# Gated-head and LRU mixer followed by a two-choice mixture-of-experts layer

A Trainium2 kernel in Tile, and a series of changes to it. Each change is traced through the code, then its result is given.

`program` interleaves `mixer_phase` and `out_phase` as generators and then runs `moe_phase`; the mixer's results pass through `y_dram` in four chunks of 512 tokens, and the router scatters each token's row and gate into two DRAM lists. `moe_phase` takes 32 experts in turn: it gathers 128 rows from `u2_dram`, transposes them on TensorE, splits them into high and low float32r parts, runs the gate, up and down matmuls, and scatters the result with an add into `z_dram`. Block 0 of each expert is unconditional; further rows run under `tc.If` in `more`, which uses `narrow` for a remainder of at most 64 rows in blocks 1 to 3. The last expert instead gathers its `z_dram` rows, finishes the layer norm and scatters to `out`, while all token rows are normalised in the `xz` tiles. Tile accesses give the semaphores, each tag has a fixed number of slots (two for "xgi"), and `keep_in_program_order` pins selected instructions.

## The kernel

This version passes the check below. Parts that the changes do not touch are left out, as marked.

~~~python
import math
import concourse.bass as bass
import concourse.tile as tile
from concourse import mybir
from concourse.masks import make_identity
F32 = mybir.dt.float32
F32R = mybir.dt.float32r
I32 = mybir.dt.int32
AF = mybir.ActivationFunctionType
ALU = mybir.AluOpType
PSUM = bass.MemoryType.PSUM
DRAM = bass.MemoryType.DRAM
P = 128
D = 1024
S = 2048
KD = D // P
NT = S // P
CH = 512
NCHUNK = S // CH
JC = CH // P
NH = 8
EPS = 1e-5
ALPHA = 2.0 ** 0.25
NE = 32
DFF = 512
BIG = 1e30
LROW = S // P * NE
OFF = 64
GC0 = math.sqrt(2.0 / math.pi)
GC1 = GC0 * 0.044715
SQRT_DH = math.sqrt(128.0)
def bc(ap, shape):
    return ap.to_broadcast(shape)
class Slots:
    def __init__(self):
        self.n = 0
        self.pieces = {}
    def at(self, d, f):
        self.pieces.setdefault(self.n + d, []).append(f)
    def within(self, q):
        for f in self.pieces.pop(self.n - 1 + q / 4, []):
            f()
    def end(self):
        n = self.n
        self.n += 1
        for f in self.pieces.pop(n, []):
            f()
    def drain(self):
        while self.pieces:
            for q in (1, 2, 3):
                self.within(q)
            self.end()
def mixer_phase(tc, A, cn, ps, slots, y_dram, rows_dram, dec_dram, mods_dram, early):
# ... lines 54 to 63 left out
    with es:
        kp = es.enter_context(tc.tile_pool(name="kp", bufs=1, reuse_waits="tile"))
        sp = es.enter_context(tc.tile_pool(name="sp", bufs=4, reuse_waits="tile"))
        xp = es.enter_context(tc.tile_pool(name="xp", bufs=4, reuse_waits="tile"))
        tp = es.enter_context(tc.tile_pool(name="tp", bufs=1, reuse_waits="tile"))
        right = es.enter_context(contextlib.ExitStack())
        up = right.enter_context(tc.tile_pool(name="up", bufs=2, side="right", reuse_waits="tile"))
        wp = right.enter_context(tc.tile_pool(name="wp", bufs=5, side="right", reuse_waits="tile"))
        top = es.enter_context(contextlib.ExitStack())
        lp = top.enter_context(tc.tile_pool(name="lp", bufs=1, reuse_waits="tile"))
        rp = top.enter_context(tc.tile_pool(name="rp", bufs=2, reuse_waits="tile"))
        def mm(*a, **k):
            tc.keep_in_program_order(nc.tensor.matmul(*a, **k))
        def tpose(o, i, idn=ident):
            tc.keep_in_program_order(nc.tensor.transpose(o, i, idn))
        def X(shape=(P, D)):
            return xp.tile(list(shape), F32, tag="x", name="x")
        def T(tag, bufs=1, shape=(P, CH), dt=F32):
            pool = lp if tag in ("wab", "xc", "g", "l1", "l2", "l3", "l4", "l5") else tp
            return pool.tile(list(shape), dt, tag=tag, name=tag, bufs=bufs)
        def pacc():
            return ps.tile([P, CH], F32, tag="acc", name="acc", bufs=3)
        def ptr():
            return ps.tile([P, CH], F32, tag="tr", name="tr", bufs=2)
# ... lines 88 to 110 left out
        def stats(x, keep=lambda op: op):
            st = sp.tile([P, 2, 6], F32, tag="st", name="st")
            for i in range(2):
                keep(nc.vector.bn_stats(st[:, i, :], x[i]))
            mv = sp.tile([P, 2], F32, tag="mv", name="mv")
            keep(nc.vector.bn_aggr(mv, st.rearrange("p a b -> p (a b)")))
            rs = sp.tile([P, 1], F32, tag="rs", name="rs")
# ... lines 118 to 120 left out
        def stats_s(x, step, s=None):
            if step == 0:
                st = sp.tile([P, 6], F32, tag="st", name="st0")
# ... lines 124 to 132 left out
            else:
                pin(nc.vector.tensor_add(rs, st[:, 3:4], st[:, 4:5]))
                pin(nc.vector.tensor_scalar(rs, rs, 1.0 / D, EPS, ALU.mult, ALU.add))
                nc.gpsimd.tensor_tensor(rs, rs, expm[:, 0:1], ALU.pow)
        def norm(x, s, keep=lambda op: op):
            for i in range(2):
                keep(nc.vector.tensor_scalar(x[i], x[i], s[0], s[1], s[2], ALU.mult))
        def norm_x(c):
            for x in zt[c]:
                norm(x, stats(x))
        load_x(0)
        colA = kp.tile([P, P], F32, name="colA")
        colB = kp.tile([P, P], F32, name="colB")
        def columns(st, col):
            t = ptr()
            tpose(t[:, :P], st, ident)
            pin(nc.vector.tensor_copy(col, t[:, :P]))
        columns(stA, colA)
        cc = kp.tile([P, KD], F32, name="cc")
        ch_ = sp.tile([P, KD], F32, tag="s8", name="ch_")
# ... lines 153 to 155 left out
        cwm = kp.tile([P, 64], F32, name="cwm")
        cbm = kp.tile([P, 16], F32, name="cbm")
        hbo = kp.tile([P, 8], F32, name="hbo")
        hbg = kp.tile([P, 16], F32, name="hbg")
        stB = T("o", 2)[:, 0:P]
        nc.gpsimd.memset(stB, 0.0)
        def load_cols():
            for lo, n, src in ((0, 32, A["b_in"][0, 0:4096]), (32, 16, A["b_in"][0, 4112:6160]),
                               (48, 16, A["b_conv_m"][0]), (64, 8, A["b_conv_r"][0]),
                               (72, 8, A["b_a"][0]), (80, 8, A["b_x"][0]),
                               (88, 8, A["mh_norm_g"][0]), (96, 8, A["lru_norm_g"][0])):
                pin(nc.sync.dma_start(stB[lo:lo + n], src.rearrange("(n p) -> n p", p=P)))
        def set_cols():
# ... lines 169 to 174 left out
            nc.vector.tensor_scalar(hbg, colB[:, 72:88], 0.5, None, ALU.mult)
        def log1p_exp_neg_abs(x, z, p, w, keep=lambda op: op):
            keep(nc.scalar.activation(z, x, AF.Abs))
            nc.scalar.activation(z, z, AF.Exp, scale=-1.0)
# ... lines 179 to 187 left out
        spz, sp2, sp4 = (kp.tile([P, 8], F32, name=n) for n in ("spz", "sp2", "sp4"))
        def softplus():
            lam = colA[:, 120:128]
            lp1 = sp.tile([P, 8], F32, tag="s8", name="lp1")
            lp2 = sp.tile([P, 8], F32, tag="s8", name="lp2")
# ... lines 193 to 197 left out
        cst = kp.tile([P, NH, 130], F32, name="cst")
        c4 = [None]
        hst = kp.tile([P, 8], F32, name="hst")
        halo = kp.tile([P, 24, 3], F32, name="halo")
# ... lines 202 to 204 left out
        for i in range(2):
            v_ = kp.tile([P, JC, 130], F32, name=f"vaug{i}")
            nc.gpsimd.memset(v_[:, :, 128:130], 1.0)
            vaug.append(v_)
        decb = kp.tile([P, 2, NH, JC], F32, name="decb")
        colsC = [kp.tile([P, JC, 24], F32, name=f"colsC{i}") for i in range(2)]
        gcar = kp.tile([NH, 1], F32, name="gcar")
        nc.gpsimd.memset(gcar, 0.0)
        bif = kp.tile([104, 1], F32, name="bif")
        nc.gpsimd.memset(bif, 0.0)
        stk = kp.tile([40, CH], F32, name="stk")
        nc.gpsimd.memset(stk, 0.0)
        ifw = kp.tile([P, KD, 104], F32R, name="ifw")
# ... lines 218 to 225 left out
        def split_if(wif):
            pin(nc.scalar.activation(ifw[:, :, 0:64], wif, AF.Copy))
            pin(nc.vector.tensor_sub(ifw[:, :, 64:104], wif[:, :, 0:40], ifw[:, :, 0:40].bitcast(F32)))
        uT = {}
        def emit_uT(c):
            uh = up.tile([P, KD, CH], F32R, tag="uh", name="uh")
            ul = up.tile([P, KD, CH], F32R, tag="ul", name="ul")
            uT[c] = (uh, ul)
            return [lambda k=k: emit_uT_k(c, (k,)) for k in range(KD)]
# ... lines 235 to 245 left out
        LRU, HEAD = (4112, 5136), (0, 1024, 2048, 3072)
# ... lines 247 to 251 left out
        def raw_w(i):
            raw = rp.tile([P, KD, P], F32, tag="raw", name="raw")
            return raw, nc.sync.dma_start(raw, w_in[:, seq[i]:seq[i] + P].rearrange("(k p) n -> p k n", p=P))
        def split_w(i, raw, keep=lambda op: op, eng=nc.vector):
            wh = wp.tile([P, KD, P], F32R, tag="wh", name="wh")
            wl = wp.tile([P, KD, P], F32R, tag="wl", name="wl")
# ... lines 258 to 262 left out
        def load_w():
            while wstate["free"] > 0 and wstate["next"] < len(seq):
                split_w(wstate["next"], raw_w(wstate["next"])[0])
        def passes(wh, wl, uh, ul):
            return ((wh, ul), (wh, uh), (wl, uh)) if wl else ((wh, ul), (wh, uh))
# ... lines 268 to 283 left out
        def end_slot():
            if not beforehand[0]:
                slots.end()
        def gates(c):
# ... lines 288 to 292 left out
            def g1():
# ... lines 294 to 296 left out
                i, f = (sp.tile([P, JC, NH], F32, tag=x_, name=x_, bufs=1) for x_ in ("gi", "gf"))
# ... lines 298 to 301 left out
                z, q, w = (sp.tile([P, JC, NH], F32, tag=x_, name=x_, bufs=1) for x_ in ("gz", "gq", "gw"))
# ... lines 303 to 305 left out
            def g2():
                pb = ptr()[:, 480:480 + JC * NH].rearrange("p (j n) -> p j n", n=NH)
                mm(pb, tri, r["lf"], start=True, stop=True)
                ab = sp.tile([P, JC, 40], F32, tag="ab", name="ab", bufs=1)
# ... lines 310 to 313 left out
            def g3():
# ... lines 315 to 321 left out
                mp = sp.tile([NH, JC], F32, tag="mp", name="mp")
# ... lines 323 to 335 left out
                dc = sp.tile([NH, JC], F32, tag="dc", name="dc")
# ... lines 337 to 345 left out
            def g4():
                t = ptr()[:, :JC * 40].rearrange("p (j n) -> p j n", n=40)
                for j in range(JC):
                    tpose(t[:, j, :], stk[:, j * P:(j + 1) * P], ident[:40, :40])
                nc.vector.tensor_copy(cc_[:, :, 8:16], t[:, :, 0:8])
                nc.vector.tensor_scalar(cc_[:, :, 16:24], t[:, :, 32:40], SQRT_DH, None, ALU.mult)
# ... lines 352 to 354 left out
        def conv(x, w0, w1, w2, w3, bias, tag):
            y = T(tag, 2)
            nc.gpsimd.tensor_scalar(y, x[:, 0:CH], w0, bias, ALU.mult, ALU.add)
            for s_, w in ((1, w1), (2, w2), (3, w3)):
                op = nc.vector.scalar_tensor_tensor(y, x[:, s_:s_ + CH], w, y, ALU.mult, ALU.add)
            tc.keep_in_program_order(op)
            return y
        def evac_halo(p, hi, bias):
            x = T("xx", 2, (P, CH + 4))
            nc.vector.tensor_copy(x[:, 0:3], halo[:, hi, :])
            nc.scalar.activation(x[:, 3:3 + CH], p, AF.Identity, bias=bias)
            nc.vector.tensor_copy(halo[:, hi, :], x[:, CH:CH + 3])
            return x
        def head(h, c, W):
# ... lines 369 to 404 left out
            def p0():
                t = ptr()
                for j in range(JC):
                    tpose(t[:, j * P:(j + 1) * P], v[:, j * P:(j + 1) * P])
                nc.scalar.activation(va[:, :, 0:P], t.rearrange("p (j e) -> p j e", e=P), AF.Copy)
# ... lines 410 to 422 left out
            def p1():
# ... lines 424 to 428 left out
                sc = ps.tile([P, CH], F32, tag="sc", name="sc", bufs=1)
# ... lines 430 to 433 left out
            def p2():
                for pr in range(JC // 2):
                    cu = ps.tile([P, 2, 130], F32, tag="pair", name="pair", bufs=2)
# ... lines 437 to 447 left out
            def p3():
                for pr in range(JC // 2):
                    nm_ = ps.tile([P, 2, 130], F32, tag="pair", name="pair", bufs=2)
# ... lines 451 to 457 left out
                    mv = sp.tile([P, 2, 2], F32, tag="mv2", name="mv2")
                    for jj in range(2):
                        st = sp.tile([P, 6], F32, tag="st1", name="st1")
                        nc.vector.bn_stats(st, nm_[:, jj, 0:P])
                        nc.vector.bn_aggr(mv[:, jj, :], st)
                    dd = sp.tile([P, 2], F32, tag="dd", name="dd")
# ... lines 464 to 485 left out
        def lru(b, c, W):
# ... lines 487 to 502 left out
            r = {}
            def whole():
                w = T("wab", 2, (P, 2, P))
                nc.sync.dma_start(w[:, 0, :], A["w_a"][0, b])
                nc.sync.dma_start(w[:, 1, :], A["w_x"][0, b])
                r["ab"] = ((w, xc),)
            def q0():
                raw = rp.tile([P, KD, P], F32, tag="raw", name="raw")[:, 0:2, :]
# ... lines 511 to 542 left out
            def q2():
# ... lines 544 to 547 left out
                ss = sp.tile([P, JC], F32, tag="ss", name="ss")
# ... lines 549 to 568 left out
        def ada_part(i):
            acc = X()
            was = {}
            def load(k):
                if k < KD:
                    was[k] = X()
                    nc.sync.dma_start(was[k], A["w_ada"][0, k * P:(k + 1) * P, (2 + i) * D:(3 + i) * D])
            def step(k):
                load(k + 2)
                wa = was.pop(k)
# ... lines 579 to 598 left out
        sh1 = kp.tile([P, KD], F32, name="sh1")
        sc1 = kp.tile([P, KD], F32, name="sc1")
        def load_ada(g):
            wa = up.tile([P, KD, CH], F32, tag="uh" if g % 2 else "ul", name="wa")
            for k in range(KD):
                src = A["w_ada"][0, k * P:(k + 1) * P, 0:2 * D].rearrange("p (s n) -> p s n", s=2)
                pin(nc.sync.dma_start(wa[:, k, :].rearrange("p (s n) -> p s n", s=2),
                                      src[:, :, 256 * g:256 * (g + 1)]))
            return wa
        def ada_sums(g, wa):
            a = T("cvq", 2)
            def step(k):
                if k == 0:
                    pin(nc.vector.tensor_scalar(a, wa[:, k, :], cc[:, k:k + 1], None, ALU.mult))
                else:
                    pin(nc.vector.scalar_tensor_tensor(a, wa[:, k, :], cc[:, k:k + 1], a, ALU.mult, ALU.add))
            return a, [lambda k=k: step(k) for k in range(KD)]
        def ada_cols(g, a):
# ... lines 617 to 619 left out
            pm = sp.tile([P, 4], F32, tag="pm", name="pm", bufs=2)
# ... lines 621 to 625 left out
        def parts(c, ks, todo):
            uh, ul = uT[c]
            for (wh, wl), m, p in todo:
                for k in ks:
                    ab = passes(wh, wl, uh, ul)
                    for n, (a, b) in enumerate(ab):
                        mm(p[:m], a[:, k, :], b[:, k, :], start=(k + n == 0), stop=(k == KD - 1 and n == len(ab) - 1))
        def bank(tag, n):
            return ps.tile([P, CH], F32, tag=tag, name="acc", bufs=n)
        def raw_pinned(i):
            raw, op = raw_w(i)
            pin(op)
            return raw
# ... lines 639 to 725 left out
        def take(names, last):
            W = {}
# ... lines 728 to 730 left out
                def done():
                    if last[0]:
                        wstate["free"] += 1
                        load_w()
                W[nm] = (*wq.pop(i), done)
            return W
        def unit(f, idx, cs, names):
            last = [False]
            W = take(names, last)
            for n, c in enumerate(cs):
                last[0] = (n == len(cs) - 1)
                yield
                f(idx, c, W)
# ... lines 744 to 798 left out
def out_phase(tc, A, cn, ps, slots, y_dram, mods_dram, z_dram, u2_dram, lists, ring):
# ... lines 800 to 802 left out
    with ExitStack() as es:
        woh = [None] * 16
        wol = [None] * 16
        def pool(name, bufs=1, side=None):
            return es.enter_context(tc.tile_pool(name=name, bufs=bufs, side=side, reuse_waits="tile"))
        def place(parts, side=None, on=es):
            p = on.enter_context(tc.tile_pool(name=f"wo{parts[0][0]}", bufs=1, side=side, reuse_waits="tile"))
            new = []
            for m, hl in parts:
                hl = [p.tile([P, D], F32R, name=f"wo{n}{m}") if n in hl else None for n in "hl"]
# ... lines 813 to 817 left out
        def mm(*a, **k):
            tc.keep_in_program_order(nc.tensor.matmul(*a, **k))
        def tpose(o, i, idn=ident):
            tc.keep_in_program_order(nc.tensor.transpose(o, i, idn))
        order = list(range(15, -1, -1))
        def X(name):
            return xp.tile([P, D], F32, tag="x", name=name)
        def load_wo(m, X):
            raw = X("raw")
            nc.sync.dma_start(raw, A["w_out"][0, m * P:(m + 1) * P, :])
            return raw
        def split_wo(m, raw):
            nc.scalar.activation(woh[m], raw, AF.Copy, scale=gcol[:, m:m + 1])
            nc.vector.scalar_tensor_tensor(wol[m], raw, gcol[:, m:m + 1], woh[m].bitcast(F32),
                                           ALU.mult, ALU.subtract)
        ysp = {}
        def load_y(t, qs=(1, 0), yq=None):
            for q in qs:
                if yq:
                    raw = X0("yr").rearrange("p (k t) -> p k t", t=P)
                else:
                    raw = rp.tile([P, 8, P], F32, tag="yr", name="yr")
                yc = y_dram[t // JC][8 * q:8 * q + 8, :, t % JC * P:(t % JC + 1) * P]
                nc.sync.dma_start(raw, yc.rearrange("k p t -> p k t"))
                h = (yq or yp).tile([P, 8, P], F32R, tag="yh", name="yh")
                lo = (yq or yp).tile([P, 8, P], F32R, tag="yl", name="yl")
# ... lines 844 to 848 left out
        def fill():
            if fills:
                fills.pop(0)()
        def banks():
            npo[0] += 1
            tags = (("acc", 3), ("acc", 3)) if npo[0] % 2 else (("acc", 3), ("sc", 1))
            return [ps.tile([P, CH], F32, tag=t, name="po", bufs=n) for t, n in tags]
# ... lines 856 to 877 left out
        with ExitStack() as first:
            yq = first.enter_context(tc.tile_pool(name="yq", bufs=1, reuse_waits="tile"))
# ... lines 880 to 915 left out
        start = tp.tile([P, 2, D], F32, tag="u2T", name="start")
# ... lines 917 to 920 left out
        for nm, src in (("g1", mods_dram[0:1]), ("lg", A["ln_g"][0, 0:1]), ("lb", A["ln_b"][0, 0:1]),
                        ("sc2", mods_dram[2:3]), ("sh2", mods_dram[1:2])):
            rowt[nm] = kp.tile([P, D], F32, name="row_" + nm)
# ... lines 924 to 929 left out
        wr = kp.tile([P, KD, 2 * NE], F32R, name="wr")
        brow = kp.tile([P, NE], F32, name="brow")
# ... lines 932 to 935 left out
        both = kp.tile([2 * NE, NE], F32, name="both")
        nc.vector.tensor_add(both, ident[0:2 * NE, 0:NE], ident[0:2 * NE, NE:2 * NE])
        nc.sync.dma_start(brow, A["b_router"].rearrange("(o n) -> o n", o=1).to_broadcast([P, NE]))
        it8 = kp.tile([P, 8], F32, name="it8")
        it32 = kp.tile([P, NE], F32, name="it32")
        nc.gpsimd.iota(it8, pattern=[[1, 8]], base=-OFF, channel_multiplier=0, allow_small_or_imprecise_dtypes=True)
        nc.gpsimd.iota(it32, pattern=[[1, NE]], base=-OFF, channel_multiplier=0, allow_small_or_imprecise_dtypes=True)
        macc = kp.tile([P, 2, NE], F32, name="macc")
        nc.gpsimd.memset(macc[:, 0, :], OFF / NE - 1.0 / P)
        src = kp.tile([P, NT, 2, 2], F32, name="src")
        nc.gpsimd.iota(src[:, :, :, 0], pattern=[[P, NT], [0, 2]], base=-S, channel_multiplier=1,
                       allow_small_or_imprecise_dtypes=True)
        def rstd(mv, eps):
            rs = sp.tile([P, 1], F32, tag="rs", name="rs")
            nc.vector.tensor_scalar(rs, mv[:, 1:2], eps, None, ALU.add)
            nc.gpsimd.tensor_tensor(rs, rs, expm[:, 0:1], ALU.pow)
            return rs
        def stats(x, eps):
            st = sp.tile([P, 2, 6], F32, tag="st", name="st")
            for i in range(2):
                nc.vector.bn_stats(st[:, i, :], x[:, i * 512:(i + 1) * 512])
            mv = sp.tile([P, 2], F32, tag="mv", name="mv")
            nc.vector.bn_aggr(mv, st.rearrange("p a b -> p (a b)"))
            return mv, rstd(mv, eps)
# ... lines 960 to 991 left out
        def route1(t, u, r):
            if t % 2 == 0:
                r["h"] = tp.tile([P, KD, 2 * P], F32R, tag="u2T", name="u2h")
                r["l"] = ulp.tile([P, KD, 2 * P], F32R, tag="u2l", name="u2l")
            ts = slice(t % 2 * P, (t % 2 + 1) * P)
            for q in range(2):
                pt = ps.tile([P, CH], F32, tag="tr", name="tr", bufs=2)
# ... lines 999 to 1005 left out
        def flat():
            return ps.tile([P, 2, 130], F32, tag="pair", name="rt", bufs=2).rearrange("p a b -> p (a b)")
        def route2(r):
            pl = flat()[0:2 * NE, 0:2 * P]
            def part(k):
                mm(pl, wr[:, k, :], r["h"][:, k, :], start=(k == 0), stop=False)
                mm(pl, wr[:, k, :], r["l"][:, k, :], start=False, stop=(k == KD - 1))
                if k == KD - 1:
                    r["lt"] = ulp.tile([P, KD * 2 * P], F32, tag="u2l", name="lt")[0:2 * NE, 0:2 * P]
                    nc.scalar.activation(r["lt"], pl, AF.Copy)
            fills.extend(lambda k=k: part(k) for k in range(KD))
        def route3(t, r):
# ... lines 1018 to 1022 left out
            def S(tag, *shape):
                return sp.tile([P, *shape], F32, tag=tag, name=tag, bufs=1)
# ... lines 1025 to 1057 left out
            M = S("sel", 2, NE)
# ... lines 1059 to 1062 left out
            nc.vector.tensor_mul(tmp, o, bc(aff[:, None, :, :], [P, 2, 2, NE]))
            nc.vector.tensor_reduce(gt, tmp, mybir.AxisListType.X, ALU.add)
            nc.vector.tensor_add(den, gt[:, 0, :], gt[:, 1, :])
            nc.vector.reciprocal(den, den)
            nc.vector.tensor_mul(src[:, t - 1:t + 1, :, 1], gt.rearrange("p j t -> p t j"), bc(den[:, :, None], [P, 2, 2]))
        def route4(t, r):
            rk = r["pr"][:, 192:192 + 2 * NE]
            mm(rk, tri, r["M"].rearrange("p t e -> p (t e)"), start=True, stop=False)
            mm(rk, ones, macc.rearrange("p t e -> p (t e)"), start=False, stop=True)
            q = sp.tile([P, 2, 2], F32, tag="q", name="q")
            tmp = sp.tile([P, 2, 2, NE], F32, tag="tmp", name="tmp", bufs=1)
            rk = rk.rearrange("p (t e) -> p t e", e=NE)
            nc.vector.tensor_mul(tmp, r["o"], bc(rk[:, None, :, :], [P, 2, 2, NE]))
            nc.vector.tensor_reduce(q, tmp, mybir.AxisListType.X, ALU.add)
            nc.vector.tensor_add(macc[:, 0, :], macc[:, 1, :], r["M"][:, 1, :])
            qi = sp.tile([P, 2, 2], I32, tag="qi", name="qi")
            nc.vector.tensor_copy(qi, q)
            nc.vector.tensor_scalar(qi, qi, P - 1, None, ALU.bitwise_and)
            lo = sp.tile([P, 2, 2], F32, tag="qlo", name="qlo")
            nc.vector.tensor_copy(lo, qi)
            ri = sp.tile([P, 2, 2], I32, tag="ri", name="ri")
            nc.vector.scalar_tensor_tensor(q, q, NE / P, r["i"], ALU.mult, ALU.add)
            nc.vector.scalar_tensor_tensor(ri, lo, LROW - NE / P, q, ALU.mult, ALU.add)
            s = src[:, t - 1:t + 1, :, 0]
            nc.vector.tensor_sub(s, s, lo.rearrange("p j t -> p t j"))
            for i in range(2):
                for j in range(2):
                    nc.gpsimd.indirect_dma_start(
                        out=lists[j], out_offset=bass.IndirectOffsetOnAxis(ap=ri[:, j, i:i + 1], axis=0),
                        in_=src[:, t - 1 + i, j, :], in_offset=None)
        for ls in lists:
            nc.sync.dma_start(ls.rearrange("(p f) c -> p (f c)", p=P), zero)
        nc.sync.dma_start(z_dram[S:S + P, :], zero)
        for t in range(NT):
            if t + 1 < NT:
# ... lines 1098 to 1100 left out
        pc = flat()
        mm(pc[:, 0:NE], ones, macc[:, 0, :], start=True, stop=True)
        nc.vector.tensor_scalar(cn["cnt"], pc[:, 0:NE], 1.0 - OFF * P / NE, None, ALU.add)
def moe_phase(tc, A, cn, u2_dram, lists, z_dram, mods_dram, out, nstat=4):
    nc = tc.nc
    ident, cnt = cn["ident"], cn["cnt"]
    SPL, LATE = 15, 9
    RAW, AHEAD = 39 - 2 * SPL, SPL - 12
    NZ = 6
    order = [4 * (i % 8) + i // 8 for i in range(NE)]
    from contextlib import ExitStack
    with ExitStack() as es:
        tp = es.enter_context(tc.tile_pool(name="tp3", bufs=1, reuse_waits="tile"))
        sp = es.enter_context(tc.tile_pool(name="sp3", bufs=1, reuse_waits="tile"))
        wp = es.enter_context(tc.tile_pool(name="wp3", bufs=SPL, reuse_waits="tile"))
        ps = es.enter_context(tc.tile_pool(name="ps3", bufs=3, space=PSUM, reuse_waits="tile"))
        keep = tc.keep_in_program_order
        def mm(*a, **k):
            keep(nc.tensor.matmul(*a, **k))
        def tpose(o, i, idn=ident):
            keep(nc.tensor.transpose(o, i, idn))
        def copy(o, i, scale=1.0):
            keep(nc.scalar.activation(o, i, AF.Copy, scale=scale))
        def sub(o, a, b):
            keep(nc.vector.tensor_sub(o, a, b))
# ... lines 1126 to 1128 left out
        def load(upto, queue=nc.sync):
            while nload[0] < min(upto, 12 * NE):
                e, i = divmod(nload[0], 12)
                e = order[e]
                t = wp.tile([P, D], F32, tag="raw", name="raw", bufs=RAW)
                if i < 8:
                    k = i % 4
                    src = A["w_up" if i >= 4 else "w_gate"][0, e, 256 * k:256 * (k + 1), :]
                    op = queue.dma_start(t.rearrange("p (k f) -> p k f", f=DFF), src.rearrange("(k p) f -> p k f", p=P))
                else:
                    op = queue.dma_start(t, A["w_down"][0, e, P * (i - 8):P * (i - 7), :])
                if queue is nc.gpsimd:
                    keep(op)
                raws[nload[0]] = t
                nload[0] += 1
        def high(e, *ks):
            if e < NE:
                for i in (12 * e + k for k in ks if 12 * e + k not in ws):
                    h = wp.tile([P, D], F32R, tag="wh", name="wh", bufs=SPL)
                    copy(h, raws[i])
                    ws[i] = [h]
        def low(e, *ks):
            if e < NE:
                for i in (12 * e + k for k in ks if len(ws[12 * e + k]) == 1):
                    lo = wp.tile([P, D], F32R, tag="wl", name="wl", bufs=SPL)
                    sub(lo, raws.pop(i), ws[i][0].bitcast(F32))
                    ws[i].append(lo)
                    load(i + 1 + RAW)
        g2row = tp.tile([P, D], F32, name="g2row")
        nc.scalar.dma_start(g2row, mods_dram[3:4].to_broadcast([P, D]))
        NB = nstat * NE
        spare = sp.tile([P, 1], F32, name="spare")
        nc.gpsimd.iota(spare, pattern=[[0, 1]], base=S, channel_multiplier=1, allow_small_or_imprecise_dtypes=True)
        def entries(src, n, tag):
            ls = []
            for j in range(2):
                l = sp.tile([P, n, 2], F32, tag=f"l{j}" + tag, name=f"l{j}")
                nc.sync.dma_start(l, src(j))
                ls.append(l)
            nc.vector.tensor_add(ls[0], ls[0], ls[1])
            rows = sp.tile([P, 2, n], I32, tag="rows" + tag, name="rows")
            nc.vector.tensor_scalar(rows[:, 1, :], ls[0][:, :, 0], spare, None, ALU.add)
            keep(nc.vector.tensor_scalar(rows[:, 0, :], rows[:, 1, :], S - 1, None, ALU.bitwise_and))
            return rows, ls[0][:, :, 1]
        nblk = sp.tile([P, NE], I32, name="nblk", bufs=1)
        nc.vector.tensor_scalar(nblk, cnt, P - 1, None, ALU.add)
        nc.vector.tensor_scalar(nblk, nblk, 7, None, ALU.arith_shift_right)
        lv = [ls.rearrange("(p f) c -> p f c", p=P) for ls in lists]
        rows_b, gate_b = entries(lambda j: lv[j][:, 0:NB, :], NB, "")
        def gather(row, xg, src=u2_dram):
            keep(nc.gpsimd.indirect_dma_start(out=xg, out_offset=None, in_=src,
                                              in_offset=bass.IndirectOffsetOnAxis(ap=row, axis=0)))
            return xg
        def fetch(e, b, xg, v=""):
            i = b * NE + e
            return (gate_b[:, i:i + 1], rows_b[:, 1, i:i + 1]), gather(rows_b[:, 0, i:i + 1], xg), v
        def fetch_at(i, xg):
            rows, gate = entries(lambda j: lv[j][:, bass.ds(i, 1), :], 1, "d")
            return (gate, rows[:, 1, :]), gather(rows[:, 0, :], xg), "i"
        def turn(f):
            at, xg, v = f
            xh = tp.tile([P, KD, P], F32R, tag="xh" + v, name="xh", bufs=1)
            xl = tp.tile([P, KD, P], F32R, tag="xl" + v, name="xl", bufs=1)
            pts = {}
            def step(q):
                pt = ps.tile([P, CH], F32, tag="tr", name="tr", bufs=3)
                for k in range(4):
                    kk = 4 * q + k
                    tpose(pt[:, k * P:(k + 1) * P], xg[:, kk * P:(kk + 1) * P])
                pts[q] = pt.rearrange("p (k t) -> p k t", t=P)
            def out(q):
                k4 = slice(4 * q, 4 * q + 4)
                copy(xh[:, k4, :], pts[q])
                sub(xl[:, k4, :], pts[q], xh[:, k4, :].bitcast(F32))
            return (at, xh, xl), step, out
        def turned(f):
            t, step, out = turn(f)
            step(0)
            step(1)
            out(0)
            out(1)
            return t
        def block(e, f, nxt=None, first=False, ahead=lambda: None):
            (gate, row), xh, xl = f
            qs = slice(0, DFF // 2), slice(DFF // 2, DFF)
            parts = (xh, 0), (xl, 0), (xh, 1)
            def ffn(pp, i0, c, n, ks=range(KD)):
                a, b = parts[n]
                for k in ks:
                    w = ws[12 * e + i0 + k // 2][b]
                    mm(pp[:, 0:c.stop - c.start], a[:, k, :], w[:, (k % 2) * DFF + c.start:(k % 2) * DFF + c.stop],
                       start=(n == 0 and k == 0), stop=(n == 2 and k == KD - 1))
            def hid(q):
                keep(nc.vector.tensor_mul(th[:, qs[q]], th[:, qs[q]], pu[q][:, 0:DFF // 2]))
            def hid_t(q):
                for k in range(qs[q].start, qs[q].stop, P):
                    tpose(pth[:, k:k + P], th[:, k:k + P])
                copy(hh[:, qs[q]], pth[:, qs[q]])
                sub(hl[:, qs[q]], pth[:, qs[q]], hh[:, qs[q]].bitcast(F32))
# ... lines 1228 to 1234 left out
            th = tp.tile([P, DFF], F32, tag="th", name="th")
            hh = tp.tile([P, DFF], F32R, tag="hh", name="hh")
            hl = tp.tile([P, DFF], F32R, tag="hl", name="hl")
# ... lines 1238 to 1241 left out
            pg, *pu = (lambda: [ps.tile([P, CH], F32, tag=t, name="pgu", bufs=n) for t, n in tags])()
# ... lines 1243 to 1254 left out
            pth = ps.tile([P, CH], F32, tag="tr", name="tr", bufs=3)
# ... lines 1256 to 1264 left out
            pd = [ps.tile([P, CH], F32, tag="pd", name="pd", bufs=2) for _ in range(2)]
# ... lines 1266 to 1283 left out
            yo = tp.tile([P, D], F32, tag="yo" if first else "yoi", name="yo")
# ... lines 1285 to 1291 left out
        def narrow(e, f):
            (gate, row), xg, v = f
            H = P // 2
            lo, hi = slice(0, H), slice(H, P)
            x2 = tp.tile([P, KD, P], F32R, tag="xh" + v, name="x2", bufs=1)
            part = tp.tile([P, D], F32, tag="xl" + v, name="part", bufs=1)[lo]
            gate2 = sp.tile([P, 1], F32, tag="gate2", name="gate2")
            copy(gate2[hi], gate[lo])
            def split(o, pt):
                copy(o[:, :, lo], pt)
                sub(o[:, :, hi], pt, o[:, :, lo].bitcast(F32))
            for k4 in (slice(0, 4), slice(4, 8)):
                pt = ps.tile([P, CH], F32, tag="tr", name="tr", bufs=3)[:, 0:4 * H]
# ... lines 1305 to 1308 left out
            def ffn(pp, i0, c, mid=None):
                for k in range(KD):
                    if mid and k == 4:
                        mid()
                    for b in range(2):
# ... lines 1314 to 1316 left out
            def fold(o, pp, w):
                copy(w, pp[hi])
                keep(nc.vector.tensor_add(o, pp[lo], w))
            th = tp.tile([P, DFF], F32, tag="th", name="th")[lo]
            h2 = tp.tile([P, 4, P], F32R, tag="hh", name="h2")
            cs = slice(0, DFF // 2), slice(DFF // 2, DFF)
            pd = [ps.tile([P, CH], F32, tag="pd", name="pd", bufs=2) for _ in range(2)]
            def hid_t(q):
                pt = ps.tile([P, CH], F32, tag="tr", name="tr", bufs=3)
                for k in range(2):
                    c = (2 * q + k) * P
                    tpose(pt[:, k * H:(k + 1) * H], th[:, c:c + P], ident[lo, lo])
                split(h2[:, 2 * q:2 * q + 2, :], pt[:, 0:P].rearrange("p (k t) -> p k t", t=H))
            def down(k):
                for b in range(2):
                    for n in range(2):
                        mm(pd[n], h2[:, k, :], ws[12 * e + 8 + k][b][:, n * CH:(n + 1) * CH],
                           start=(k + b == 0), stop=(k + b == 4))
            for q, c in enumerate(cs):
                pg = ps.tile([P, CH], F32, tag="gui", name="pg", bufs=1)
                pu = ps.tile([P, CH], F32, tag="tr", name="pu", bufs=3)
                ffn(pg, 0, c)
                fold(th[:, c], pg[:, 0:DFF // 2], part[:, c])
                keep(nc.scalar.activation(th[:, c], th[:, c], AF.Silu))
                ffn(pu, 4, c, (lambda: hid_t(0)) if q else None)
                fold(part[:, c], pu[:, 0:DFF // 2], part[:, DFF + c.start:DFF + c.stop])
                keep(nc.vector.tensor_mul(th[:, c], th[:, c], part[:, c]))
            down(0)
            hid_t(1)
# ... lines 1346 to 1348 left out
            yo = tp.tile([P, D], F32, tag="yoi", name="yo")[lo]
            for n in range(2):
                ns = slice(n * CH, (n + 1) * CH)
                copy(part[:, ns], pd[n][hi], scale=gate2[hi])
                keep(nc.vector.scalar_tensor_tensor(yo[:, ns], pd[n][lo], gate[lo], part[:, ns], ALU.mult, ALU.add))
            return yo, row[lo], True
        def scaled(o):
            yo, row, scale = o
            if scale:
                keep(nc.gpsimd.tensor_mul(yo, yo, g2row[0:yo.shape[0]]))
            return yo, row
        def scatter(yo, row, to, **k):
            keep(nc.gpsimd.indirect_dma_start(out=to, out_offset=bass.IndirectOffsetOnAxis(ap=row, axis=0),
                                              in_=yo, in_offset=None, **k))
        def store(o):
            scatter(*scaled(o), z_dram, compute_op=ALU.add)
        def rows_tile(v=""):
            return tp.tile([P, D], F32, tag="xg" + v, name="xg", bufs=2 if v else 1)
        def gather_z(row):
            return gather(row, rows_tile("i")[0:row.shape[0]], z_dram)
        def finish(o, z):
            x, row = scaled(o)
            n = x.shape[0]
            st = sp.tile([P, 16], F32, tag="st", name="st")[0:n]
            mv, rs = st[:, 12:14], st[:, 14:15]
            for i in range(2):
                ns = slice(i * CH, (i + 1) * CH)
                nc.vector.tensor_add(x[:, ns], x[:, ns], z[0:n, ns])
                nc.vector.bn_stats(st[:, 6 * i:6 * i + 6], x[:, ns])
            nc.vector.bn_aggr(mv, st[:, 0:12])
            nc.vector.tensor_scalar(rs, mv[:, 1:2], EPS, None, ALU.add)
            nc.gpsimd.tensor_tensor(rs, rs, cn["mhalf"][0:n, 0:1], ALU.pow)
            nc.vector.scalar_tensor_tensor(x, x, mv[:, 0:1], lg[0:n], ALU.subtract, ALU.mult)
            nc.vector.scalar_tensor_tensor(x, x, rs, lb[0:n], ALU.mult, ALU.add)
            return x, row
        def stats_z(x, keep=lambda op: op):
            st = sp.tile([P, 3], F32, tag="sz", name="sz", bufs=4)
            nmu, ss, rs = (st[:, i:i + 1] for i in range(3))
            nc.scalar.activation(junk, x, AF.Copy, scale=-1.0 / D, accum_out=nmu)
            nc.scalar.activation(junk, x, AF.Square, bias=nmu, accum_out=ss)
            keep(nc.vector.tensor_scalar(rs, ss, 1.0 / D, EPS, ALU.mult, ALU.add))
            keep(nc.gpsimd.tensor_tensor(rs, rs, cn["mhalf"][:, 0:1], ALU.pow))
            return nmu, rs
        def norm_z(t, x, st, keep=lambda op: op):
            nmu, rs = st
            keep(nc.vector.scalar_tensor_tensor(x, x, nmu, lg, ALU.add, ALU.mult))
            def rest():
                keep(nc.vector.scalar_tensor_tensor(x, x, rs, lb, ALU.mult, ALU.add))
                nc.sync.dma_start(out[t * P:(t + 1) * P, :], x)
            return rest
        load(RAW)
        high(0, *range(RAW))
        cur = fetch(order[0], 0, rows_tile())
        low(0, *range(AHEAD))
        cur = turned(cur)
        nxt = fetch(order[1], 0, rows_tile())
        for i in range(NE - 1):
            e = order[i]
            n = nc.values_load(cnt[0:1, e:e + 1], min_val=0, max_val=S)
            cur, o = block(i, cur, nxt, first=True, ahead=lambda: tc.mark_branch_hint_location(f"more{i}", hint=n > P, engines=list(mybir.ALL_ENGINES)))
            xn = rows_tile() if i + 2 < NE else None
            def both():
                f = fetch(order[i + 2], 0, xn) if i + 2 < NE else None
                store(o)
                return f
            def more(i, n, b, f, xs, put, beside=lambda: None):
                e = order[i]
                with tc.If(n > b * P + P // 2) as wide:
                    t = turned(f)
                    if b + 1 < nstat:
                        f2 = fetch(e, b + 1, xs, "i")
                    put(block(i, t)[1], beside)
                    with tc.If(n > (b + 1) * P):
                        if b + 1 < nstat:
                            more(i, n, b + 1, f2, xs, put)
                        else:
                            nb = nc.values_load(nblk[0:1, e:e + 1], min_val=0, max_val=S // P)
                            with tc.For_i(nstat, nb, 1) as b:
                                put(block(i, turned(fetch_at(b * NE + e, xs)))[1])
                with wide.Else():
                    put(narrow(i, f), beside)
            with tc.If(n > P, preferred_fallthrough_block=True, label=f"more{i}") as cmp:
                xs = rows_tile("i")
                f = fetch(e, 1, xs, "i")
                nxt = both()
                more(i, n, 1, f, xs, lambda o, beside=None: store(o))
            with cmp.Else():
                both()
        i, e = NE - 1, order[NE - 1]
        junk = rows_tile()
        z = gather_z(cur[0][1])
        def room(tag, name):
            return wp.tile([P, D], F32, tag=tag, name=name, bufs=RAW if tag == "raw" else SPL)
# ... lines 1442 to 1444 left out
        nc.scalar.dma_start(lb, A["ln_b"][0, 1:2].to_broadcast([P, D]))
        _, o = block(i, cur, first=True)
        n = nc.values_load(cnt[0:1, e:e + 1], min_val=0, max_val=S)
        fin = finish(o, z)
        xz += [room("raw", "xz") for t in range(RAW)]
        xz += [room(t, "xz") for t in ("wh", "wl", "wh")]
        for t in range(NT):
            keep(nc.sync.dma_start(xz[t], z_dram[t * P:(t + 1) * P, :]))
        for t in range(NZ):
            norm_z(t, xz[t], stats_z(xz[t]))()
        def rest():
            cur = norm_z(NZ, xz[NZ], stats_z(xz[NZ], keep), keep)
            for t in range(NZ, NT):
                nxt = norm_z(t + 1, xz[t + 1], stats_z(xz[t + 1], keep), keep) if t + 1 < NT else None
                cur()
                cur = nxt
            scatter(*fin, out)
        def put(o, beside=lambda: None):
            r = finish(o, gather_z(o[1]))
            beside()
            scatter(*r, out)
        with tc.If(n > P) as cmp:
            xs = rows_tile("i")
            more(i, n, 1, fetch(e, 1, xs, "i"), xs, put, rest)
        with cmp.Else():
            rest()
def program(tc, A, out):
    from contextlib import ExitStack
    with ExitStack() as es:
        cp = es.enter_context(tc.tile_pool(name="cp", bufs=1, reuse_waits="tile"))
        dp = es.enter_context(tc.tile_pool(name="dp", bufs=1, space=DRAM))
        cn = consts(tc, cp)
        y_dram = [dp.tile([16, P, CH], F32, name=f"y_dram{c}") for c in range(NCHUNK)]
        rows_dram = dp.tile([2, NH, S], F32, name="rows_dram")
        dec_dram = dp.tile([NCHUNK, NH, JC], F32, name="dec_dram")
        mods_dram = dp.tile([4, D], F32, name="mods_dram")
        z_dram = dp.tile([S + P, D], F32, name="z_dram")
        u2_dram = dp.tile([S, D], F32, name="u2_dram")
        lists = [dp.tile([P * LROW, 2], F32, name=f"list{j}") for j in range(2)]
        with tc.tile_pool(name="ps", bufs=1, space=PSUM, reuse_waits="tile") as ps:
            slots = Slots()
            ring = []
            outs = out_phase(tc, A, cn, ps, slots, y_dram, mods_dram, z_dram, u2_dram, lists, ring)
            def early(X):
                ring.append(X)
                next(outs)
            mixer = mixer_phase(tc, A, cn, ps, slots, y_dram, rows_dram, dec_dram, mods_dram, early)
            for step in (mixer, outs, mixer, outs):
                next(step, None)
        moe_phase(tc, A, cn, u2_dram, lists, z_dram, mods_dram, out)
def consts(tc, cp):
    nc = tc.nc
    cn = {}
    ident = cp.tile([P, P], F32, name="ident")
    make_identity(nc, ident)
    ones = cp.tile([P, P], F32, name="ones")
    nc.gpsimd.memset(ones, 1.0)
    mask = cp.tile([P, P], F32, name="mask")
# ... lines 1503 to 1505 left out
    tri = cp.tile([P, P], F32, name="tri")
    nc.gpsimd.affine_select(tri, ones, pattern=[[1, P]], compare_op=ALU.is_ge, fill=0.0, base=0,
                            channel_multiplier=-1)
    cn["tri"] = tri
    mhalf = cp.tile([P, 8], F32, name="mhalf")
    nc.gpsimd.memset(mhalf, -0.5)
    tiny = cp.tile([P, 1], F32, name="tiny")
    nc.gpsimd.memset(tiny, 1e-34)
    cn["gcol"] = cp.tile([P, 16], F32, name="gcol")
    cn["cnt"] = cp.tile([P, NE], I32, name="cnt")
    cn.update(ident=ident, ones=ones, mask=mask, mhalf=mhalf, tiny=tiny)
    return cn
_INS = ["x", "c", "w_ada", "b_ada", "w_in", "b_in", "w_conv_m", "b_conv_m", "mh_norm_g", "w_conv_r", "b_conv_r",
        "w_a", "b_a", "w_x", "b_x", "lru_lambda", "lru_norm_g", "w_out", "w_router", "b_router",
        "w_gate", "w_up", "w_down", "ln_g", "ln_b"]
def kernel(**inputs):
    import numpy as np
    import concourse.bacc as bacc
    from concourse.bass_utils import run_bass_kernel_spmd
    nc = bacc.Bacc("TRN2", target_bir_lowering=False, num_devices=1)
    arrays, A = {}, {}
    for name in _INS:
        a = np.ascontiguousarray(inputs[name])
        arrays[f"in_{name}_dram"] = a
        A[name] = nc.dram_tensor(f"in_{name}_dram", a.shape, mybir.dt.from_np(a.dtype), kind="ExternalInput").ap()
    out = nc.dram_tensor("out_0_dram", (S + P, D), F32, kind="ExternalOutput").ap()
# ... lines 1532 to 1536 left out
~~~

## The check

Each version is built for the chip and then run in the instruction-level simulator with its race detector on. The run must end, and the outputs must be finite and agree with the reference within bounds. A version can fail by a data race (a PSUM bank conflict among them), a semaphore race, a deadlock, NaN or inf, wrong values, a read of memory that it has not written, or a refusal by the build. The simulator fills memory that was never written with NaN and refuses most reads of bytes that still belong to an earlier tile. Tile gives a tile its slot at its first write; tiles of one tag take their slots in the order in which the code first writes them, while other ready work may be reordered; a deadlock over slots is found when the kernel is built.

## Change 1, to the kernel above

~~~diff
--- before.py
+++ after.py
@@ -1101,7 +1101,7 @@
         pc = flat()
         mm(pc[:, 0:NE], ones, macc[:, 0, :], start=True, stop=True)
         nc.vector.tensor_scalar(cn["cnt"], pc[:, 0:NE], 1.0 - OFF * P / NE, None, ALU.add)
-def moe_phase(tc, A, cn, u2_dram, lists, z_dram, mods_dram, out, nstat=4):
+def moe_phase(tc, A, cn, u2_dram, lists, z_dram, mods_dram, out, nstat=3):
     nc = tc.nc
     ident, cnt = cn["ident"], cn["cnt"]
     SPL, LATE = 15, 9
@@ -1396,6 +1396,42 @@
                 keep(nc.vector.scalar_tensor_tensor(x, x, rs, lb, ALU.mult, ALU.add))
                 nc.sync.dma_start(out[t * P:(t + 1) * P, :], x)
             return rest
+        half = sp.tile([P, NE], I32, name="half", bufs=1)
+        for k in range(2):
+            part = sp.tile([P, NE], I32, name="part", bufs=1) if k else half
+            nc.vector.tensor_scalar(part, cnt, -(k + 1) * P - 1, None, ALU.add)
+            nc.vector.tensor_scalar(part, part, 6, None, ALU.arith_shift_right)
+            nc.vector.tensor_scalar(part, part, 0, None, ALU.is_equal)
+        nc.vector.tensor_add(half, half, part)
+        third = sp.tile([P, NE], F32, name="third", bufs=1)
+        nc.vector.tensor_scalar(third, cnt, 2 * P, None, ALU.is_gt)
+        rows_n = sp.tile([P, 2, NE], I32, name="rows_n", bufs=1)
+        gate_n = sp.tile([P, NE], F32, name="gate_n", bufs=1)
+        def choose(o, a, b, t):
+            nc.vector.tensor_sub(t, b, a)
+            nc.vector.tensor_mul(t, t, third)
+            nc.vector.tensor_add(o, a, t)
+        b1, b2 = slice(NE, 2 * NE), slice(2 * NE, 3 * NE)
+        step = sp.tile([P, NE], F32, name="step", bufs=1)
+        for k in range(2):
+            choose(rows_n[:, k, :], rows_b[:, k, b1], rows_b[:, k, b2], step)
+        choose(gate_n, gate_b[:, b1], gate_b[:, b2], step)
+        def rest_rows(i):
+            e = order[i]
+            xs, xw = rows_tile("i"), rows_tile("i")
+            return ((gate_n[:, e:e + 1], rows_n[:, 1, e:e + 1]), gather(rows_n[:, 0, e:e + 1], xs), "i"), fetch(e, 1, xw, "i")
+        def rest(i, n, fs, put):
+            e = order[i]
+            few = nc.values_load(half[0:1, e:e + 1], min_val=0, max_val=1)
+            with tc.If(few > 0, preferred_fallthrough_block=True):
+                tc.mark_branch_hint_location(f"second{i}", hint=n > P + P // 2, engines=list(mybir.ALL_ENGINES))
+                put(narrow(i, fs[0]))
+            with tc.If(n > P + P // 2, preferred_fallthrough_block=True, label=f"second{i}"):
+                put(block(i, turned(fs[1]))[1])
+                with tc.If(n > 2 * P + P // 2, preferred_fallthrough_block=True):
+                    nb = nc.values_load(nblk[0:1, e:e + 1], min_val=0, max_val=S // P)
+                    with tc.For_i(2, nb, 1) as b:
+                        put(block(i, turned(fetch_at(b * NE + e, rows_tile("i"))))[1])
         load(RAW)
         high(0, *range(RAW))
         cur = fetch(order[0], 0, rows_tile())
@@ -1411,27 +1447,10 @@
                 f = fetch(order[i + 2], 0, xn) if i + 2 < NE else None
                 store(o)
                 return f
-            def more(i, n, b, f, xs, put, beside=lambda: None):
-                e = order[i]
-                with tc.If(n > b * P + P // 2) as wide:
-                    t = turned(f)
-                    if b + 1 < nstat:
-                        f2 = fetch(e, b + 1, xs, "i")
-                    put(block(i, t)[1], beside)
-                    with tc.If(n > (b + 1) * P):
-                        if b + 1 < nstat:
-                            more(i, n, b + 1, f2, xs, put)
-                        else:
-                            nb = nc.values_load(nblk[0:1, e:e + 1], min_val=0, max_val=S // P)
-                            with tc.For_i(nstat, nb, 1) as b:
-                                put(block(i, turned(fetch_at(b * NE + e, xs)))[1])
-                with wide.Else():
-                    put(narrow(i, f), beside)
             with tc.If(n > P, preferred_fallthrough_block=True, label=f"more{i}") as cmp:
-                xs = rows_tile("i")
-                f = fetch(e, 1, xs, "i")
+                fs = rest_rows(i)
                 nxt = both()
-                more(i, n, 1, f, xs, lambda o, beside=None: store(o))
+                rest(i, n, fs, store)
             with cmp.Else():
                 both()
         i, e = NE - 1, order[NE - 1]
@@ -1452,22 +1471,20 @@
             keep(nc.sync.dma_start(xz[t], z_dram[t * P:(t + 1) * P, :]))
         for t in range(NZ):
             norm_z(t, xz[t], stats_z(xz[t]))()
-        def rest():
+        def last():
             cur = norm_z(NZ, xz[NZ], stats_z(xz[NZ], keep), keep)
             for t in range(NZ, NT):
                 nxt = norm_z(t + 1, xz[t + 1], stats_z(xz[t + 1], keep), keep) if t + 1 < NT else None
                 cur()
                 cur = nxt
             scatter(*fin, out)
-        def put(o, beside=lambda: None):
-            r = finish(o, gather_z(o[1]))
-            beside()
-            scatter(*r, out)
+        def put(o):
+            scatter(*finish(o, gather_z(o[1])), out)
         with tc.If(n > P) as cmp:
-            xs = rows_tile("i")
-            more(i, n, 1, fetch(e, 1, xs, "i"), xs, put, rest)
+            last()
+            rest(i, n, rest_rows(i), put)
         with cmp.Else():
-            rest()
+            last()
 def program(tc, A, out):
     from contextlib import ExitStack
     with ExitStack() as es:
~~~

This version lowers `nstat` to 3 and replaces the recursive `more` with `rest`, which runs one `narrow` on rows preselected in `rows_n` and `gate_n`, then whole blocks. Two things are to be checked: whether `half`, `third` and the block conditions cover each row of every count exactly once, and whether every `gather_z` tile in `put` gets one of the two "xgi" slots while `fs[1]` is still unread.

`half` is 1 where `cnt - 129` or `cnt - 257`, shifted right by 6, is 0: counts 129 to 192 and 257 to 320. `third` picks block 2 above 256 and block 1 otherwise, so `narrow` gets the remainder. Block 1 runs whole above 192, and the loop runs blocks 2 to `nb - 1` above 320. Each row runs once.

Inside the expert loop `put` is `store`, which makes no "xgi" tile. For the last expert, `rest_rows` writes `xs` and `xw`, two slots of two. The block `with tc.If(few > 0` then holds `narrow(i, fs[0])`, the only reader of `xs`, and `gather_z`, whose `rows_tile("i")` is a third tile.

Both earlier tiles were made outside that block, which is scheduled as one unit. `xs` is released after it, and `xw` after the later block that reads `fs[1]`. The block needs a slot to start. `xs` waits for this block, and `xw` for the later one, whose own `gather_z` tile is first written after this one's. The loop's two tiles beside `xw` are a second shortage, standing behind this one.

Verdict: it deadlocks.

Result: the version deadlocked.

~~~text
DeadlockException: Deadlock detected!
Tile xg_39936 (needed by I-39787, BassTileConditionalBlock from kernel.py::1426) is waiting for a slot of tag 'xgi' of pool 'tp3' (bufs=2); all of that tag's slots are held by xg_39765, xg_39766.
If the tiles on a line above must be live at the same time, raise bufs= for their tag or give some of them another tag.
  line 1549, in kernel: with tile.TileContext(nc) as tc:
~~~

## Change 2, to the kernel above

~~~diff
--- before.py
+++ after.py
@@ -1101,7 +1101,7 @@
         pc = flat()
         mm(pc[:, 0:NE], ones, macc[:, 0, :], start=True, stop=True)
         nc.vector.tensor_scalar(cn["cnt"], pc[:, 0:NE], 1.0 - OFF * P / NE, None, ALU.add)
-def moe_phase(tc, A, cn, u2_dram, lists, z_dram, mods_dram, out, nstat=4):
+def moe_phase(tc, A, cn, u2_dram, lists, z_dram, mods_dram, out, nstat=3):
     nc = tc.nc
     ident, cnt = cn["ident"], cn["cnt"]
     SPL, LATE = 15, 9
@@ -1396,6 +1396,42 @@
                 keep(nc.vector.scalar_tensor_tensor(x, x, rs, lb, ALU.mult, ALU.add))
                 nc.sync.dma_start(out[t * P:(t + 1) * P, :], x)
             return rest
+        half = sp.tile([P, NE], I32, name="half", bufs=1)
+        for k in range(2):
+            part = sp.tile([P, NE], I32, name="part", bufs=1) if k else half
+            nc.vector.tensor_scalar(part, cnt, -(k + 1) * P - 1, None, ALU.add)
+            nc.vector.tensor_scalar(part, part, 6, None, ALU.arith_shift_right)
+            nc.vector.tensor_scalar(part, part, 0, None, ALU.is_equal)
+        nc.vector.tensor_add(half, half, part)
+        third = sp.tile([P, NE], F32, name="third", bufs=1)
+        nc.vector.tensor_scalar(third, cnt, 2 * P, None, ALU.is_gt)
+        rows_n = sp.tile([P, 2, NE], I32, name="rows_n", bufs=1)
+        gate_n = sp.tile([P, NE], F32, name="gate_n", bufs=1)
+        def choose(o, a, b, t):
+            nc.vector.tensor_sub(t, b, a)
+            nc.vector.tensor_mul(t, t, third)
+            nc.vector.tensor_add(o, a, t)
+        b1, b2 = slice(NE, 2 * NE), slice(2 * NE, 3 * NE)
+        step = sp.tile([P, NE], F32, name="step", bufs=1)
+        for k in range(2):
+            choose(rows_n[:, k, :], rows_b[:, k, b1], rows_b[:, k, b2], step)
+        choose(gate_n, gate_b[:, b1], gate_b[:, b2], step)
+        def rest_rows(i):
+            e = order[i]
+            xs, xw = rows_tile("i"), rows_tile("i")
+            return ((gate_n[:, e:e + 1], rows_n[:, 1, e:e + 1]), gather(rows_n[:, 0, e:e + 1], xs), "i"), fetch(e, 1, xw, "i")
+        def rest(i, n, fs, put):
+            e = order[i]
+            few = nc.values_load(half[0:1, e:e + 1], min_val=0, max_val=1)
+            with tc.If(few > 0, preferred_fallthrough_block=True):
+                tc.mark_branch_hint_location(f"second{i}", hint=n > P + P // 2, engines=list(mybir.ALL_ENGINES))
+                store(narrow(i, fs[0]))
+            with tc.If(n > P + P // 2, preferred_fallthrough_block=True, label=f"second{i}"):
+                store(block(i, turned(fs[1]))[1])
+                with tc.If(n > 2 * P + P // 2, preferred_fallthrough_block=True):
+                    nb = nc.values_load(nblk[0:1, e:e + 1], min_val=0, max_val=S // P)
+                    with tc.For_i(2, nb, 1) as b:
+                        put(block(i, turned(fetch_at(b * NE + e, rows_tile("i"))))[1])
         load(RAW)
         high(0, *range(RAW))
         cur = fetch(order[0], 0, rows_tile())
@@ -1411,27 +1447,10 @@
                 f = fetch(order[i + 2], 0, xn) if i + 2 < NE else None
                 store(o)
                 return f
-            def more(i, n, b, f, xs, put, beside=lambda: None):
-                e = order[i]
-                with tc.If(n > b * P + P // 2) as wide:
-                    t = turned(f)
-                    if b + 1 < nstat:
-                        f2 = fetch(e, b + 1, xs, "i")
-                    put(block(i, t)[1], beside)
-                    with tc.If(n > (b + 1) * P):
-                        if b + 1 < nstat:
-                            more(i, n, b + 1, f2, xs, put)
-                        else:
-                            nb = nc.values_load(nblk[0:1, e:e + 1], min_val=0, max_val=S // P)
-                            with tc.For_i(nstat, nb, 1) as b:
-                                put(block(i, turned(fetch_at(b * NE + e, xs)))[1])
-                with wide.Else():
-                    put(narrow(i, f), beside)
             with tc.If(n > P, preferred_fallthrough_block=True, label=f"more{i}") as cmp:
-                xs = rows_tile("i")
-                f = fetch(e, 1, xs, "i")
+                fs = rest_rows(i)
                 nxt = both()
-                more(i, n, 1, f, xs, lambda o, beside=None: store(o))
+                rest(i, n, fs, store)
             with cmp.Else():
                 both()
         i, e = NE - 1, order[NE - 1]
@@ -1452,22 +1471,20 @@
             keep(nc.sync.dma_start(xz[t], z_dram[t * P:(t + 1) * P, :]))
         for t in range(NZ):
             norm_z(t, xz[t], stats_z(xz[t]))()
-        def rest():
+        def last():
             cur = norm_z(NZ, xz[NZ], stats_z(xz[NZ], keep), keep)
             for t in range(NZ, NT):
                 nxt = norm_z(t + 1, xz[t + 1], stats_z(xz[t + 1], keep), keep) if t + 1 < NT else None
                 cur()
                 cur = nxt
             scatter(*fin, out)
-        def put(o, beside=lambda: None):
-            r = finish(o, gather_z(o[1]))
-            beside()
-            scatter(*r, out)
+        def put(o):
+            scatter(*finish(o, gather_z(o[1])), out)
         with tc.If(n > P) as cmp:
-            xs = rows_tile("i")
-            more(i, n, 1, fetch(e, 1, xs, "i"), xs, put, rest)
+            last()
+            rest(i, n, rest_rows(i), put)
         with cmp.Else():
-            rest()
+            last()
 def program(tc, A, out):
     from contextlib import ExitStack
     with ExitStack() as es:
~~~

This version lowers `nstat` to 3 and replaces `more` with `rest`, which calls `store` after `narrow` and the second block and `put` inside the loop. Two things are to be checked: whether `half`, `third` and the block conditions cover each row of every count exactly once, and whether every row the last expert computes in `rest` reaches `out` in its finished form.

The two passes over `k` mark counts 129 to 192 and 257 to 320 in `half`, and `third` switches the narrow rows from block 1 to block 2 above 256. Whole block 1 needs a count above 192, and the loop from block 2 a count above 320. The ranges meet without overlap, so each row is computed once.

For the last expert `narrow` and block 1 go to `store`, which adds into `z_dram`. The `xz` tiles were loaded from `z_dram` before that, and `out` receives only `xz`, `fin` and what `put` scatters, so the stored rows never arrive finished. That is a fault of values, and the build comes first.

There, the `n > 2 * P + P // 2` block writes two "xgi" tiles with this `put`: the one for `fetch_at` and the one in `gather_z`. `xw` was made outside the enclosing `second{i}` block and keeps its slot until that block ends. This block cannot start until as many slots are free as its body uses: one is free, two are used, and the other waits for the block that contains this one.

Verdict: it deadlocks.

Result: the version deadlocked.

~~~text
DeadlockException: Deadlock detected!
Tile xg_40106 (needed by I-40079, BassTileConditionalBlock from kernel.py::1431) is waiting for a slot of tag 'xgi' of pool 'tp3' (bufs=2); only 1 of that tag's slots is held (by xg_39766), but this control-flow block can't start until as many are free as its body uses.
If the tiles on a line above must be live at the same time, raise bufs= for their tag or give some of them another tag.
  line 1549, in kernel: with tile.TileContext(nc) as tc:
~~~

## Change 3, to the kernel above

This one passes the check and is taken as given; a later change starts from it.

~~~diff
--- before.py
+++ after.py
@@ -1156,6 +1156,8 @@
                     load(i + 1 + RAW)
         g2row = tp.tile([P, D], F32, name="g2row")
         nc.scalar.dma_start(g2row, mods_dram[3:4].to_broadcast([P, D]))
+        def rows_tile(v=""):
+            return tp.tile([P, D], F32, tag="xg" + v, name="xg", bufs=2 if v else 1)
         NB = nstat * NE
         spare = sp.tile([P, 1], F32, name="spare")
         nc.gpsimd.iota(spare, pattern=[[0, 1]], base=S, channel_multiplier=1, allow_small_or_imprecise_dtypes=True)
@@ -1452,22 +1454,38 @@
             keep(nc.sync.dma_start(xz[t], z_dram[t * P:(t + 1) * P, :]))
         for t in range(NZ):
             norm_z(t, xz[t], stats_z(xz[t]))()
-        def rest():
+        def last():
             cur = norm_z(NZ, xz[NZ], stats_z(xz[NZ], keep), keep)
             for t in range(NZ, NT):
                 nxt = norm_z(t + 1, xz[t + 1], stats_z(xz[t + 1], keep), keep) if t + 1 < NT else None
                 cur()
                 cur = nxt
             scatter(*fin, out)
+        def more(i, n, b, f, xs, put, beside=lambda: None):
+            e = order[i]
+            with tc.If(n > b * P + P // 2) as wide:
+                t = turned(f)
+                if b + 1 < nstat:
+                    f2 = fetch(e, b + 1, xs, "i")
+                put(block(i, t)[1], beside)
+                with tc.If(n > (b + 1) * P):
+                    if b + 1 < nstat:
+                        more(i, n, b + 1, f2, xs, put)
+                    else:
+                        nb = nc.values_load(nblk[0:1, e:e + 1], min_val=0, max_val=S // P)
+                        with tc.For_i(nstat, nb, 1) as b:
+                            put(block(i, turned(fetch_at(b * NE + e, xs)))[1])
+            with wide.Else():
+                put(narrow(i, f), beside)
         def put(o, beside=lambda: None):
             r = finish(o, gather_z(o[1]))
             beside()
             scatter(*r, out)
         with tc.If(n > P) as cmp:
             xs = rows_tile("i")
-            more(i, n, 1, fetch(e, 1, xs, "i"), xs, put, rest)
+            more(i, n, 1, fetch(e, 1, xs, "i"), xs, put, last)
         with cmp.Else():
-            rest()
+            last()
 def program(tc, A, out):
     from contextlib import ExitStack
     with ExitStack() as es:
~~~

## Change 4, on top of change 3

~~~diff
--- before.py
+++ after.py
@@ -1164,7 +1164,10 @@
         def entries(src, n, tag):
             ls = []
             for j in range(2):
-                l = sp.tile([P, n, 2], F32, tag=f"l{j}" + tag, name=f"l{j}")
+                if j and not tag:
+                    l = rows_tile("i")[:, 0:2 * n].rearrange("p (n c) -> p n c", c=2)
+                else:
+                    l = sp.tile([P, n, 2], F32, tag=f"l{j}" + tag, name=f"l{j}")
                 nc.sync.dma_start(l, src(j))
                 ls.append(l)
             nc.vector.tensor_add(ls[0], ls[0], ls[1])
@@ -1398,6 +1401,48 @@
                 keep(nc.vector.scalar_tensor_tensor(x, x, rs, lb, ALU.mult, ALU.add))
                 nc.sync.dma_start(out[t * P:(t + 1) * P, :], x)
             return rest
+        def small(name, dt, *shape):
+            return sp.tile([P, *shape, NE], dt, name=name, bufs=1)
+        half, rows_n, gate_n = small("half", I32), small("rows_n", I32, 2), small("gate_n", F32)
+        nc.vector.tensor_scalar(half, cnt, -1, None, ALU.add)
+        nc.vector.tensor_scalar(half, half, 6, None, ALU.arith_shift_right)
+        at = [small(f"at{k}", F32) for k in range(1, nstat)]
+        for k in range(1, nstat):
+            nc.vector.tensor_scalar(at[k - 1], half, 2 * k, None, ALU.is_equal)
+        for o, src in ((gate_n, gate_b), (rows_n[:, 0], rows_b[:, 0]), (rows_n[:, 1], rows_b[:, 1])):
+            for k in range(1, nstat):
+                t = small("chosen", F32)
+                nc.vector.tensor_mul(o if k == 1 else t, at[k - 1], src[:, k * NE:(k + 1) * NE])
+                if k > 1:
+                    nc.vector.tensor_add(o, o, t)
+        nc.vector.tensor_add(at[0], at[0], at[1])
+        nc.vector.tensor_add(half, at[0], at[2])
+        def rest_rows(i):
+            e = order[i]
+            xs, xw = rows_tile("i"), rows_tile("i")
+            return ((gate_n[:, e:e + 1], rows_n[:, 1, e:e + 1]), gather(rows_n[:, 0, e:e + 1], xs), "i"), fetch(e, 1, xw, "i"), xs
+        def rest(i, n, fs):
+            e = order[i]
+            few = nc.values_load(half[0:1, e:e + 1], min_val=0, max_val=1)
+            def tell(k):
+                tc.mark_branch_hint_location(f"whole{k}.{i}", hint=n > k * P + P // 2, engines=list(mybir.ALL_ENGINES))
+            def whole(k):
+                return tc.If(n > k * P + P // 2, preferred_fallthrough_block=True, label=f"whole{k}.{i}")
+            with tc.If(few > 0, preferred_fallthrough_block=True):
+                tell(1)
+                store(narrow(i, fs[0]))
+            with whole(1):
+                tell(2)
+                t = turned(fs[1])
+                f = fetch(e, 2, fs[2], "i")
+                store(block(i, t)[1])
+                with whole(2):
+                    tell(3)
+                    store(block(i, turned(f))[1])
+                    with whole(3):
+                        nb = nc.values_load(nblk[0:1, e:e + 1], min_val=0, max_val=S // P)
+                        with tc.For_i(3, nb, 1) as b:
+                            store(block(i, turned(fetch_at(b * NE + e, fs[2])))[1])
         load(RAW)
         high(0, *range(RAW))
         cur = fetch(order[0], 0, rows_tile())
@@ -1413,27 +1458,10 @@
                 f = fetch(order[i + 2], 0, xn) if i + 2 < NE else None
                 store(o)
                 return f
-            def more(i, n, b, f, xs, put, beside=lambda: None):
-                e = order[i]
-                with tc.If(n > b * P + P // 2) as wide:
-                    t = turned(f)
-                    if b + 1 < nstat:
-                        f2 = fetch(e, b + 1, xs, "i")
-                    put(block(i, t)[1], beside)
-                    with tc.If(n > (b + 1) * P):
-                        if b + 1 < nstat:
-                            more(i, n, b + 1, f2, xs, put)
-                        else:
-                            nb = nc.values_load(nblk[0:1, e:e + 1], min_val=0, max_val=S // P)
-                            with tc.For_i(nstat, nb, 1) as b:
-                                put(block(i, turned(fetch_at(b * NE + e, xs)))[1])
-                with wide.Else():
-                    put(narrow(i, f), beside)
             with tc.If(n > P, preferred_fallthrough_block=True, label=f"more{i}") as cmp:
-                xs = rows_tile("i")
-                f = fetch(e, 1, xs, "i")
+                fs = rest_rows(i)
                 nxt = both()
-                more(i, n, 1, f, xs, lambda o, beside=None: store(o))
+                rest(i, n, fs)
             with cmp.Else():
                 both()
         i, e = NE - 1, order[NE - 1]
~~~

This version loads the second list into an "xgi" tile, preselects each expert's narrow rows into `rows_n` and `gate_n`, and replaces the loop's `more` with `rest`. Two things are to be checked: whether `half`, the `at` masks and the `whole` conditions cover each row exactly once, and whether the list tile, `xs` and `xw` share the two "xgi" slots with every read preceding the overwrite.

`half` first holds `(cnt - 1) >> 6`, and `at[k - 1]` marks the value `2 * k`: counts 128k+1 to 128k+64 for k = 1, 2, 3. There `rows_n` and `gate_n` are block k plus zeros; the Trainium skill's page "VectorE: DVE Perf Modes" calls integers exact below 2^24, and rows stay below 2176. `half` ends as the sum of the masks. The `whole` blocks open above 192, 320 and 448, so count 400 runs blocks 1 and 2 whole and block 3 in `narrow`, and from 449 the loop takes blocks 3 to `nb - 1`. Each row runs once.

The list tile's only read is `nc.vector.tensor_add(ls[0], ls[0], ls[1])`, so its slot is free before the experts. `fetch_at` passes "d" and stays in `sp`. `rest_rows` takes two slots, and `rest` takes none: both later fetches rewrite `fs[2]`, which is `xs`. The first stands behind `narrow`'s block, the second behind `turned(f)`, and the tracked write-after-read dependencies order them. The tail's `more` holds `xs` and one `gather_z` tile at a time.

Verdict: it passes the check.

Result: the version passed the check.

## Change 5, on top of change 4

~~~diff
--- before.py
+++ after.py
@@ -1367,8 +1367,6 @@
                                               in_=yo, in_offset=None, **k))
         def store(o):
             scatter(*scaled(o), z_dram, compute_op=ALU.add)
-        def rows_tile(v=""):
-            return tp.tile([P, D], F32, tag="xg" + v, name="xg", bufs=2 if v else 1)
         def gather_z(row):
             return gather(row, rows_tile("i")[0:row.shape[0]], z_dram)
         def finish(o, z):
@@ -1420,7 +1418,7 @@
         def rest_rows(i):
             e = order[i]
             xs, xw = rows_tile("i"), rows_tile("i")
-            return ((gate_n[:, e:e + 1], rows_n[:, 1, e:e + 1]), gather(rows_n[:, 0, e:e + 1], xs), "i"), fetch(e, 1, xw, "i"), xs
+            return ((gate_n[:, e:e + 1], rows_n[:, 1, e:e + 1]), gather(rows_n[:, 0, e:e + 1], xs), "i"), fetch(e, 1, xw, "i")
         def rest(i, n, fs):
             e = order[i]
             few = nc.values_load(half[0:1, e:e + 1], min_val=0, max_val=1)
@@ -1434,7 +1432,7 @@
             with whole(1):
                 tell(2)
                 t = turned(fs[1])
-                f = fetch(e, 2, fs[2], "i")
+                f = fetch(e, 2, rows_tile("i"), "i")
                 store(block(i, t)[1])
                 with whole(2):
                     tell(3)
@@ -1442,7 +1440,7 @@
                     with whole(3):
                         nb = nc.values_load(nblk[0:1, e:e + 1], min_val=0, max_val=S // P)
                         with tc.For_i(3, nb, 1) as b:
-                            store(block(i, turned(fetch_at(b * NE + e, fs[2])))[1])
+                            store(block(i, turned(fetch_at(b * NE + e, rows_tile("i"))))[1])
         load(RAW)
         high(0, *range(RAW))
         cur = fetch(order[0], 0, rows_tile())
~~~

This version removes the second `rows_tile` definition and gives the third block's fetch and each loop fetch a new `rows_tile("i")` instead of reusing `fs[2]`. Two things are to be checked: whether each new "xgi" tile finds a slot whose former tile has had its last read on every branch path, and whether the remaining `rows_tile` serves all callers with the same tags and buffer counts.

In `rest_rows`, `xs` and `xw` fill both "xgi" slots. The block on `few > 0` is now the last user of `xs`, so that slot frees behind it, and `f = fetch(e, 2, rows_tile("i"), "i")` in `whole(1)` takes it. `xw` is read inside `whole(1)` but was made outside, so it keeps its slot until `whole(1)` has run. The tile of `f` is made before `whole(2)` and read by `turned(f)` inside it, so it is held until `whole(2)` has run.

`whole(2)` also contains `whole(3)`, whose loop writes a further `rows_tile("i")`. A conditional block is scheduled as one unit and needs that slot to start. Two of two are held: one is released after `whole(2)`, the other after `whole(1)`, which contains `whole(2)`. Neither can come first.

The remaining `rows_tile` is bound before `entries` and has the removed one's body: tag `"xg" + v`, shape `[P, D]`, two buffers for "i" and one otherwise. That place holds, and the circle over slots stops the build.

Verdict: it deadlocks.

Result: the version deadlocked.

~~~text
DeadlockException: Deadlock detected!
Tile xg_17160 (needed by I-16979, BassTileConditionalBlock from kernel.py::1437) is waiting for a slot of tag 'xgi' of pool 'tp3' (bufs=2); all of that tag's slots are held by xg_16640, xg_16853.
If the tiles on a line above must be live at the same time, raise bufs= for their tag or give some of them another tag.
  line 1576, in kernel: with tile.TileContext(nc) as tc:
~~~
